# A change to a kernel

A Trainium2 kernel in raw Bass. Each change is traced through the code before it is run; then its result is given, and at the end why.

## The inputs

From the reference program:

~~~python
D_MODEL = 1024
BATCH = 1
SEQ = 1024
DEPTH = 1
DEC_BATCH = 8
DEC_SEQ = 1
PAST_LEN = 8192
PAGE_SIZE = 128
N_MEM = 256
POOL_WIDTH = D_MODEL // 2
POOL_WINDOWS = (2, 4, 8, 16)
N_POOL_GROUPS = len(POOL_WINDOWS)
POOL_GROUP = POOL_WIDTH // N_POOL_GROUPS
POOL_BUF = max(POOL_WINDOWS) - 1
MLSTM_HEADS = 4
MLSTM_WIDTH = D_MODEL
MLSTM_DH = MLSTM_WIDTH // MLSTM_HEADS
MLSTM_CHUNK = 64
XATTN_HEADS = 4
XATTN_WIDTH = D_MODEL // 2
XATTN_DH = XATTN_WIDTH // XATTN_HEADS
N_BRANCH = 3
D_FF = 4 * D_MODEL
N_IN = POOL_WIDTH + 4 * MLSTM_WIDTH + 2 * MLSTM_HEADS + XATTN_WIDTH + N_BRANCH * D_MODEL
EPS = 1e-6
NEG_INF = -1e30
kernel_name = 'hybrid_pool_mlstm_memxattn_decode_step'
_drawn_inputs = setup_inputs
def setup_inputs(seed: int = 0) -> dict:
    key = jax.random.key(seed)
    ks = jax.random.split(key, 32)
    f32 = jnp.float32
    def nrm(k, shape, scale):
        return jax.random.normal(k, shape, f32) * scale
    def gain(k, shape):
        return 1.0 + 0.05 * jax.random.normal(k, shape, f32)
    ig_bias = nrm(ks[14], (DEPTH, MLSTM_HEADS), 0.1)
    fg_bias = 3.0 + jnp.linspace(0.0, 3.0, MLSTM_HEADS, dtype=f32)[None, :] + nrm(ks[15], (DEPTH, MLSTM_HEADS), 0.1)
    return {
        'x_prompt': nrm(ks[0], (BATCH, SEQ, D_MODEL), 1.0),
        'x_sample': nrm(ks[1], (DEC_BATCH, DEC_SEQ, D_MODEL), 1.0),
        'mem_prompt': nrm(ks[2], (BATCH, N_MEM, D_MODEL), 1.0),
        'state_pool_buf': nrm(ks[3], (DEPTH, DEC_BATCH, POOL_BUF, POOL_WIDTH), 1.0),
        'state_mlstm_C': nrm(ks[4], (DEPTH, DEC_BATCH, MLSTM_HEADS, MLSTM_DH, MLSTM_DH), 0.1),
        'state_mlstm_n': nrm(ks[5], (DEPTH, DEC_BATCH, MLSTM_HEADS, MLSTM_DH), 0.1),
        'state_mlstm_m': nrm(ks[6], (DEPTH, DEC_BATCH, MLSTM_HEADS), 0.5),
        'cache_mem_k': nrm(ks[7], (DEPTH, DEC_BATCH, N_MEM, XATTN_HEADS, XATTN_DH), 1.0),
        'cache_mem_v': nrm(ks[8], (DEPTH, DEC_BATCH, N_MEM, XATTN_HEADS, XATTN_DH), 1.0),
        'g_pre_mix': gain(ks[9], (DEPTH, D_MODEL)),
        'w_in': nrm(ks[10], (DEPTH, D_MODEL, N_IN), D_MODEL ** -0.5),
        'b_if': jnp.concatenate([ig_bias, fg_bias], axis=-1),
        'w_pool': nrm(ks[11], (DEPTH, N_POOL_GROUPS, POOL_GROUP, POOL_GROUP), POOL_GROUP ** -0.5),
        'pool_scale': gain(ks[12], (DEPTH, POOL_WIDTH)),
        'g_mem': gain(ks[13], (DEPTH, D_MODEL)),
        'w_mem_kv': nrm(ks[16], (DEPTH, D_MODEL, 2 * XATTN_WIDTH), D_MODEL ** -0.5),
        'w_br_pool': nrm(ks[17], (DEPTH, POOL_WIDTH, D_MODEL), POOL_WIDTH ** -0.5),
        'w_br_mlstm': nrm(ks[18], (DEPTH, MLSTM_WIDTH, D_MODEL), MLSTM_WIDTH ** -0.5),
        'w_br_xattn': nrm(ks[19], (DEPTH, XATTN_WIDTH, D_MODEL), XATTN_WIDTH ** -0.5),
        'w_out': nrm(ks[20], (DEPTH, D_MODEL, D_MODEL), D_MODEL ** -0.5),
        'g_post_mix': gain(ks[21], (DEPTH, D_MODEL)),
        'g_pre_mlp': gain(ks[22], (DEPTH, D_MODEL)),
        'w_ff1': nrm(ks[23], (DEPTH, D_MODEL, D_FF), D_MODEL ** -0.5),
        'w_ff2': nrm(ks[24], (DEPTH, D_FF, D_MODEL), D_FF ** -0.5),
        'g_post_mlp': gain(ks[25], (DEPTH, D_MODEL)),
    }
def setup_inputs(seed=0):
    import zlib
    import numpy as np
    out = dict(_drawn_inputs(seed))
    spreads = {}
    factors = {}
    for name, (base, spread) in spreads.items():
        noise = np.random.default_rng([zlib.crc32(name.encode()), seed]).standard_normal(out[name].shape)
        drawn = base * np.exp(spread * noise) if base else spread * noise
        out[name] = __import__('jax').numpy.asarray(drawn.astype(out[name].dtype))
    for name, factor in factors.items():
        out[name] = (out[name] * factor).astype(out[name].dtype)
    return out
~~~

## The kernel

This version passes the check below. Parts that the changes do not touch are left out, as marked.

~~~python
import concourse.bass as bass
from concourse import mybir
from contextlib import ExitStack
F32 = mybir.dt.float32
F32R = mybir.dt.float32r
BF16 = mybir.dt.bfloat16
ACT = mybir.ActivationFunctionType
ALU = mybir.AluOpType
AX = mybir.AxisListType
P = 128
D = 1024
T = 1024
ND = 8
N = T + ND
# ... lines 15 to 17 left out
HEADS = 4
L = 128
NC = T // L
MEM = 256
# ... lines 22 to 30 left out
SLAB_MERGE = SLAB_HEAD + HEADS * SLABS_PER_HEAD
# ... lines 32 to 37 left out
UNIT_POOL = UNIT_HEAD + HEADS * UNITS_PER_HEAD
# ... lines 39 to 47 left out
def hybrid_layer(nc, w_stream, xT, memT, vecs, b_if, w_pool, poolbuf, stC, stn, stm, ckT, cv,
                 o_y, o_pool, o_C, o_m, o_kv, o_pool_s, o_C_s, o_n_s,
                 d_side, d_x1, d_qk, d_v, d_f):
    with ExitStack() as ctx:
        def sb(name, shape, dt=F32):
            return ctx.enter_context(nc.sbuf_tensor(name, shape, dt))
        def overlap(*groups):
            sizes = []
            made = []
            for group in groups:
                with ExitStack() as own:
                    made.append([own.enter_context(nc.sbuf_tensor(n, s, d)) for n, s, d in group])
                size = 0
                for _, s, d in group:
                    b = 2 if d == BF16 else 4
                    for e in s[1:]:
                        b *= e
                    size += -(-b // 32) * 32
                sizes.append(size)
# ... lines 67 to 77 stand in the diff
            [("x1_back", [P, KD, N], F32)],
            [("f0_hi", [P, KD, N], F32R), ("f0_lo", [P, KD, N], F32R)],
            [("_a1", [P, KD, N], F32), ("f0_raw", [P, KD, N], F32)])
        (acc,), (R, gf, gi, lf, bb, mm_, tg, wi_diag, mprev, wsel, mem_std) = overlap(
            [("acc", [P, KD, N], F32)],
            [("R", [P, N], F32), ("gf", [4, N], F32), ("gi", [4, N], F32), ("lf", [4, N], F32),
             ("bb", [4, N], F32), ("mm_", [4, N], F32), ("tg", [4, N], F32), ("wi_diag", [4, NC + 2 * ND, 4], F32), ("mprev", [4, NC + 1], F32),
             ("wsel", [4, NC + 2 * ND], F32), ("mem_std", [P, 2, MEM], F32)])
        ((q_h, k_h, kw_all, v_all, o_h, y_hi, y_lo, side_t, qs, ks, kw, SW, Cn, num,
          dC, qkb, dtmp, ns),
         (x_in, rstd0, rstd0b, sq0, mem_in, m_hi, m_lo),
         (yp_hi, yp_lo, yx_hi, yx_lo, gates),
         (_p0, _p1, win_a, win_b, pool_d, inv_count, bufT, wp,
          win_c, win_d, win_e, win_f),
         (_q0, bC_hi, bC_lo, zsq, wcA_hi, wcA_lo),
         (x_r,),
         (f1_hi, f1_lo),
         (_q1, fsq, frb),
         (_q2, bC_hraw, bC_raw, _q4, _q5, wcA_raw),
         (_q7, f1_raw)) = overlap(
# ... lines 98 to 103 left out
            [("x_in", [P, KD, N], F32), ("rstd0", [P, N], F32),
             ("rstd0b", [P, N], F32), ("sq0", [P, 2, N], F32), ("mem_in", [P, KD, MEM], F32),
             ("m_hi", [P, KD, MEM], F32R), ("m_lo", [P, KD, MEM], F32R)],
# ... lines 107 to 123 left out
        (w_raw,), (w_x_hi, w_x_lo) = overlap(
            [("w_raw", [P, 2, 1024], F32)],
            [("w_x_hi", [P, 1024], F32R), ("w_x_lo", [P, 1024], F32R)])
        w_hi = sb("w_hi", [P, 2, 1024], F32R)
        (w_lo,), (w_lo_raw,) = overlap([("w_lo", [P, 2, 1024], F32R)], [("w_lo_raw", [P, 2, 1024], F32)])
        vec = sb("vec", [P, 44])
        bif = sb("bif", [4, 2])
        ident = sb("ident", [P, P])
        mask = sb("mask", [P, P])
        A_m = sb("A_m", [P, NC, L])
        ones = sb("ones", [P, P])
        eps = sb("eps", [P, 1])
        (A_row, head_sel, cols, col, decays, dw, wv, qkd, dcol, rdiag, num_d, yd), (wcD_hi, wcD_lo), (_d0, wcD_raw) = overlap(
            [("A_row", [4, N], F32), ("head_sel", [4, P], F32), ("cols", [P, NC + 1, 4, 4], F32), ("col", [P, 5], F32),
             ("decays", [P, NC, 4], F32), ("dw", [P, 2, ND, 4], F32), ("wv", [P, 2, ND], F32), ("qkd", [ND, 512], F32),
             ("dcol", [ND, 8], F32), ("rdiag", [ND, ND], F32), ("num_d", [P, 2, ND], F32), ("yd", [P, 2, ND], F32)],
            [("wcD_hi", [P, 1024], F32R), ("wcD_lo", [P, 1024], F32R)],
            [("_d0", [P, 1024], F32), ("wcD_raw", [P, 1024], F32)])
        m_out = sb("m_out", [4, 1 + ND])
# ... lines 143 to 148 stand in the diff
            return ctx.enter_context(nc.semaphore(name))
        s_set_up = sem("set_up")
        s_const_loaded = sem("const_loaded")
        s_mem_loaded = sem("mem_loaded")
        s_slab_split = sem("slab_split")
        s_mem_norm = sem("mem_norm")
        s_mem_ready = sem("mem_ready")
        s_mem_taken = sem("mem_taken")
        s_memv_t = sem("memv_t")
        s_memv_taken = sem("memv_taken")
        s_kv_stored = sem("kv_stored")
        s_x_sq = sem("x_sq")
        s_x_sq_used = sem("x_sq_used")
        s_x_std = sem("x_std")
        s_x_h = sem("x_h")
        s_x_hi = sem("x_hi")
        s_x_lo = sem("x_lo")
        s_x_lo_pool = sem("x_lo_pool")
# ... lines 167 to 202 left out
        s_dve_step = sem("dve_step")
        s_u_loaded = sem("u_loaded")
        s_xq_loaded = sem("xq_loaded")
        s_pool_state_ready = sem("pool_state_ready")
        s_pool_d_ready = sem("pool_d_ready")
# ... lines 208 to 224 left out
        s_dsoftmax = sem("dsoftmax")
        s_dattn_split = sem("dattn_split")
        s_dkeys_used = sem("dkeys_used")
        s_dvalues_used = sem("dvalues_used")
        s_dvalues_taken = sem("dvalues_taken")
# ... lines 230 to 309 left out
        b_sum = [[b_room(f0_raw, p, s) for s in range(2)] for p in range(4)] + [[bC_raw[:, :, qt[s]] for s in range(2)]]\
# ... lines 311 to 368 left out
        f_raw = [f0_raw, f1_raw]
        f_hi = [f0_hi, f1_hi]
        f_lo = [f0_lo, f1_lo]
# ... lines 372 to 374 left out
        def _(sp):
            def slab(n, slot, split):
                if split is not None:
                    sp.wait_ge(s_slab_split, split)
                src = w_stream[n] if isinstance(n, int) else w_stream[bass.ds(n, 1)].rearrange("a p c -> (a p) c")
# ... lines 380 to 393 left out
            with sp.Fori(0, HEADS) as h:
# ... lines 395 to 397 left out
                with sp.Fori(0, NC // 2) as c2:
                    for e in range(2):
                        c = 2 * c2 + e
                        sp.wait_ge(s_dqk_stored, 16 * (h + 1))
                        sp.dma_start(dC[:, :, :], stC[bass.ds(h, 1), bass.ds(c, 1)].rearrange("a b p k c -> (a b p) k c"))\
                            .then_inc(s_dstate_loaded, 16)
                        sp.dma_start(qkb[:, :], d_qk[bass.ds(h, 1), bass.ds(c, 1)].rearrange("a b n -> (a b) n")
                                     .to_broadcast([P, 512])).then_inc(s_dstate_loaded, 16)
                        sp.wait_ge(s_dstate_step, 3 * (NC * h + c + 1))
                        sp.dma_start(o_C_s[bass.ds(h, 1), bass.ds(c, 1)].rearrange("a b p k c -> (a b p) k c"), dC[:, :, :])\
# ... lines 408 to 415 left out
            sp.wait_ge(s_group_ready[2], UNIT_HEAD + UNITS_PER_HEAD * (HEADS - 1) + 16)
            for k in range(4):
                sp.dma_start(u_pad[:, k, 16:16 + N], d_side[k]).then_inc(s_u_loaded, 16)
            for k in range(4):
                sp.dma_start(xq[:, k, :], d_side[4 + k]).then_inc(s_xq_loaded, 16)
            def cache(b, slot, values):
                src = (cv if values else ckT)[bass.ds(b, 1)].rearrange("a p k c -> (a p) (k c)")
                sp.dma_start(cache_t[:, slot, :], src).then_inc(s_cache_loaded[slot], 16)
            def keys(b):
                dst = (cache_t[:, 0, :], cache_t[:, 1, :], P_sb[:, :, :], PT_sb[:, :, :])[b % 4]
# ... lines 426 to 442 left out
            def pool_gates(j):
                for g in range(NG):
                    if not isinstance(j, int) or j:
                        sp.wait_ge(s_pool_added, NG * (j - 1) + g + 1)
                    sp.dma_start(gates[:, g, 0:2, :], d_side[bass.ds(8 + 3 * j, 2), :, tok[g]].rearrange("b p t -> p b t"))\
# ... lines 448 to 461 left out
            for c in range(NC):
                if c + 2 < ND:
                    sp.wait_ge(s_dvalues_used, c + 1)
# ... lines 465 to 534 left out
            for r in range(4):
# ... lines 536 to 540 left out
                sp.dma_start(f0_raw[:, 2 * r:2 * r + 2, :], d_f[2 * r:2 * r + 2].rearrange("a p t -> p a t"))\
# ... lines 542 to 545 left out
            for u in range(32):
# ... lines 547 to 555 left out
                if u == 24:
                    sp.wait_ge(s_group_ready[2], UNIT_FF + 24)
                    sp.wait_ge(s_x1_stored, 64)
                    sp.dma_start(x1_back[:, :, :], d_x1).then_inc(s_x3_loaded, 16)
                if u + 4 < 32:
                    w2_slab(u + 4)
            for g in range(NG):
                m = y_pool[g]
                sp.wait_ge(s_y_ready_pool, sum(y_pool[:g + 1]))
                sp.dma_start(o_y[:, 0:m, tok[g]], x1_back[:, 0:m, tok[g]]).then_inc(s_y_stored, 16)
                sp.wait_ge(s_y_ready, KD * (g + 1) - sum(y_pool[:g + 1]))
                sp.dma_start(o_y[:, m:KD, tok[g]], x1_back[:, m:KD, tok[g]]).then_inc(s_y_stored, 16)
            sp.wait_ge(s_y_stored, 16 * 2 * NG)
        @block.gpsimd
        def _(pool):
            for tile_, value in ((ident, 0.0), (mask, 0.0), (ones, 1.0), (eps, EPS)):
                pool.memset(tile_[:, :], value).then_inc(s_set_up, 1)
            pool.wait_ge(s_set_up, 4)
            pool.affine_select(out=ident[:, :], in_=ident[:, :], compare_op=ALU.not_equal, fill=1.0, base=0,
                               pattern=[[-1, P]], channel_multiplier=1).then_inc(s_set_up, 1)
            pool.affine_select(out=mask[:, :], in_=mask[:, :], compare_op=ALU.is_ge, fill=MASKED, base=0,
                               pattern=[[1, P]], channel_multiplier=-1).then_inc(s_set_up, 1)
            def split(n, slot, used=None, by_scalar=False):
                pool.wait_ge(s_slab_loaded[slot], 16 * (n // 2 + 1) if isinstance(n, int) else 8 * (n - slot) + 16)
                if used is not None:
                    pool.wait_ge(*used)
                if by_scalar:
                    pool.wait_ge(s_hi_made, n + 1)
                    pool.tensor_tensor(w_lo[:, slot, :], w_raw[:, slot, :], w_hi[:, slot, :].bitcast(F32), ALU.subtract)\
                        .then_inc(s_slab_split, 1)
                    return
                pool.tensor_tensor(w_hi[:, slot, :], w_raw[:, slot, :], ones[:, 0:1].to_broadcast([P, 1024]), ALU.mult).then_inc(s_hi_made, 1)
                pool.wait_ge(s_hi_made, n + 1)
# ... lines 589 to 594 stand in the diff
                    pool.wait_ge(s_x_hi, g * KD + k + 1)
                    pool.tensor_tensor(h_lo[:, k, tok[g]], x_in[:, k, tok[g]], h_hi[:, k, tok[g]].bitcast(F32), ALU.subtract)\
                        .then_inc(s_x_lo_pool, 1)
            split(1, 1)
            x_lo(0)
            pool.wait_ge(s_mem_norm, 5)
            pool.tensor_tensor(m_lo[:, :, :], mem_in[:, :, :], m_hi[:, :, :].bitcast(F32), ALU.subtract).then_inc(s_mem_norm, 1)
            x_lo(1)
            x_lo(2)
            for n in range(2, SLAB_HEAD):
                split(n, n % 2, by_scalar=True)
            for n in (SLAB_HEAD, SLAB_HEAD + 1):
                split(n, n % 2, (s_mem_ready, n - 2))
            pool.wait_ge(s_bcast_ready, 1)
            pool.memset(acc[:, :, :], 0.0).then_inc(s_cleared, 1)
            with pool.Fori(0, HEADS) as h:
                for j in range(2, SLABS_PER_HEAD + 2):
                    d = j - 2
                    units = d + 1 if d < 16 else 20 + 4 * (d - 16)
# ... lines 614 to 630 left out
            pool.wait_ge(s_xq_loaded, 64)
            for c in range(NC):
                if c:
                    pool.wait_ge(s_xbias_ready, c + 1)
                pool.tensor_copy(xs_t[:, :, :], xq[:, :, c * L:(c + 1) * L]).then_inc(s_xs_staged, 1)
# ... lines 636 to 722 left out
            for g in range(NG):
                for k in range(y_pool[g]):
                    pool.wait_ge(s_y_scaled, g * KD + k + 1)
                    pool.tensor_tensor(x1_back[:, k, tok[g]], x1_back[:, k, tok[g]], acc[:, k, tok[g]], ALU.add)\
                        .then_inc(s_y_ready_pool, 1)
        @block.tensor
        def _(pe):
# ... lines 730 to 751 left out
            pe.wait_ge(s_set_up, 4)
            pe.wait_ge(s_set_up, 6)
            for g in range(NG):
                if g == 1:
                    pe.wait_ge(s_mem_norm, 1)
                    for k in range(KD):
                        last = pe.matmul(b_U[:, 0:MEM], ones[:, :], mem_sq[:, k, :], start=k == 0, stop=k == 7)
                    last.then_inc(s_mem_norm, 1)
                for k in range(KD):
                    i = g * KD + k
                    pe.wait_ge(s_x_sq, i + 1)
                    pe.matmul((b_S, b_W, b_N)[g][:, 0:G], ones[:, :], sq_ring(i % 6), start=k == 0, stop=k == 7)\
# ... lines 764 to 769 left out
            def gate_tables():
                pe.wait_ge(s_gate_step, 6)
                for c in range(NC + 1):
                    w = L if c < NC else ND
                    b = (b_S, b_W, b_N)[c // 4]
                    last = pe.transpose(b[0:w, (c % 4) * P:(c % 4 + 1) * P], R[:, c * L:c * L + w], ident[:, :])
                    if c in (3, 7, 8):
                        last.then_inc(s_table_t, 1)
                pe.matmul(b_N[:, 256:352], ones[0:4, :], wi_diag[:, :, :].rearrange("p c h -> p (c h)"),
                          start=True, stop=True).then_inc(s_bcast_ready, 1)
            pe.wait_ge(s_mem_norm, 6)
            for n in range(8):
                if n == 7:
                    gate_tables()
                pe.wait_ge(s_slab_split, SLAB_MEM + n + 1)
                if n >= 2:
                    pe.wait_ge(s_mem_taken, n - 1)
                product((b_I, b_U)[n % 2][:, 0:MEM], [(a, b, m_hi[:, k, :], m_lo[:, k, :])
                        for k, (a, b) in enumerate(w_blocks((SLAB_MEM + n) % 2, KD, P, 0))]).then_inc(s_mem_ready, 1)
            pe.wait_ge(s_mem_taken, 8)
            for m in range(2):
                for j in range(4):
# ... lines 792 to 798 stand in the diff
                def transposes(src, ready, taken):
                    for r in range(4):
                        for c in (2 * r, 2 * r + 1):
                            for k in range(2):
                                last = pe.transpose(b_tr[r][:, (c % 2) * 256 + k * P:(c % 2) * 256 + (k + 1) * P],
                                                    src[:, k, c * L:(c + 1) * L], ident[:, :])
                        last.then_inc(ready, 1)
                for j in range(3):
                    h_unit(n0 + j, sl[j], t0 + j)
                for g in range(NG):
                    pe.wait_ge(s_group_free[g], t0 + 2)
                transposes(o_h, s_vT_ready, None)
                for j in range(3, 7):
                    h_unit(n0 + j, sl[j], t0 + j)
                for g in range(NG):
                    pe.wait_ge(s_group_free[g], t0 + 6)
                pe.wait_ge(s_vT_taken, 4 * h + 4)
                transposes(k_h, s_kT_ready, None)
                for i, src in enumerate((q_h, k_h)):
                    for k in range(2):
                        last = pe.transpose(b_U[0:ND, (2 * i + k) * P:(2 * i + k + 1) * P], src[:, k, T:N], ident[:, :])
# ... lines 820 to 824 left out
                for i, b in enumerate((b_W, b_N)):
# ... lines 826 to 829 left out
                with pe.Fori(0, NC // 2) as c2:
                    for e in range(2):
# ... lines 832 to 837 left out
                        for k in range(2):
                            last = pe.matmul(b_S[:, 0:L], ks[:, k, :], qs[:, k, :], start=k == 0, stop=k == 1)
# ... lines 840 to 843 left out
                        vc = v_all[:, bass.ds(c, 1), :].rearrange("p a n -> p (a n)")
                        pe.matmul(b_N[:, 0:257], SW[:, :], vc, start=True, stop=True)
# ... lines 846 to 848 left out
                        for k in range(2):
                            last = pe.matmul((b_U, b_W)[k][:, 0:257], kw[:, k * P:(k + 1) * P], vc, start=True, stop=True)
                        last.then_inc(s_update_ready, 1)
                        h_group(slot, 1, t)
                        pe.wait_ge(s_hn_ready, i1)
                        for k in range(2):
                            last = pe.transpose(b_S[:, P + k * P:P + (k + 1) * P], num[:, k * P:(k + 1) * P], ident[:, :])
                        last.then_inc(s_hT_ready, 1)
                        h_group(slot, 2, t)
                pe.wait_ge(s_dinv, 2 * h + 1)
                pe.wait_ge(s_dy_step, 4 * h + 1)
                pe.matmul(b_U[:, 0:ND], ones[0:ND, :], rdiag[:, :], start=True, stop=True).then_inc(s_dinv, 1)
                pe.wait_ge(s_y_step, 3 * (NC * h + NC))
                for j in range(8):
                    sj = 16 + j // 4
                    if j % 4 == 0:
                        pe.wait_ge(s_slab_split, n0 + sj + 1)
                    for g in range(NG):
                        if j == 0 and g == 2:
                            pe.wait_ge(s_dy_step, 4 * h + 4)
# ... lines 869 to 900 stand in the diff
                wb = w_blocks((SLAB_MERGE + e // 2) % 2, 4, 256, (e % 2) * P)
                group(g, UNIT_MERGE + 8 * branch + 4 * i + e,
                      [(*wb[k], hi[:, k, tok[g]], lo[:, k, tok[g]]) for k in range(4)])
            pe.wait_ge(s_kv_loaded, 32)
            with pe.Fori(0, 2) as i:
                for e in range(4):
                    c = 4 * i + e
                    pe.wait_ge(s_xs_staged, c + 1)
                    for hh in range(4):
                        last = pe.matmul((b_S, b_W)[hh // 2][:, (hh % 2) * MEM:(hh % 2 + 1) * MEM], xs_t[:, hh, :], kv_in[:, hh, :],
                                         start=True, stop=True)
                        if hh % 2:
                            last.then_inc(s_xscores_ready, 1)
                    merge_group(i, e, 0, 0, yp_hi, yp_lo)
                    merge_group(i, e, 1, 0, yp_hi, yp_lo)
                    merge_group(i, e, 2, 0, yp_hi, yp_lo)
                    pe.wait_ge(s_xprob_ready, c + 1)
                    for q in range(8):
                        last = pe.transpose((b_N, b_I)[q // 4][:, (q % 4) * P:(q % 4 + 1) * P],
                                            P_sb[:, q // 2, (q % 2) * P:(q % 2 + 1) * P], ident[:, :])
# ... lines 921 to 923 left out
                    for hh in range(4):
                        for m in range(2):
                            last = pe.matmul(b_S[:, hh:hh + 1], cache_t[:, e % 2, m * 512 + hh * P:m * 512 + (hh + 1) * P],
                                             dec_probs[:, bass.ds(m * 32 + hh * 8 + c, 1)], start=m == 0, stop=m == 1)
                    last.then_inc(s_dvalues_used, 1)
                    for hh in range(4):
                        if hh % 2 == 0:
                            pe.wait_ge(s_xprobT_taken, 2 * c + 1 + hh // 2)
                        for m in range(2):
                            last = pe.matmul(b_U[:, hh * P:(hh + 1) * P], v_in[:, m, hh * P:(hh + 1) * P], PT_sb[:, 2 * hh + m, :],
                                             start=m == 0, stop=m == 1)
                    last.then_inc(s_xo_ready, 1)
                    pe.wait_ge(s_dvalues_taken, c + 1)
            pe.wait_ge(s_xo_lo, NC - 1)
            with pe.Fori(0, 2) as i:
# ... lines 939 to 1015 left out
            for k in range(KD):
                pe.wait_ge((s_f_row_lo, s_f_row_lo_dve)[k % 2], k // 2 + 1)
                for u in range(2):
                    if k == 0:
                        pe.wait_ge(s_w2_lo, u + 1)
                    for g in range(NG):
# ... lines 1022 to 1026 left out
                        for i, (st, mv) in enumerate(((w2_hi[u], f0_hi), (w2_lo[u], f0_hi), (w2_hi[u], f0_lo))):
# ... lines 1028 to 1037 left out
            def f_mean(g):
                i = 15 + 4 * g
                pe.wait_ge(s_f_summed, f_sums(i))
                pe.matmul((b_I, b_U, b_S)[g][:, 0:G], ones[:, :], frb[:, tok[g]], start=True, stop=False)
                pe.wait_ge(s_f_squared, i + 1)
                pe.matmul((b_I, b_U, b_S)[g][:, 0:G], ones[:, :], fsq[:, i % 3, :], start=False, stop=True).then_inc(s_f_ssq, 1)
# ... lines 1044 to 1052 left out
        def _(act):
# ... lines 1054 to 1056 left out
            act.wait_ge(s_set_up, 4)
# ... lines 1058 to 1064 left out
            def x_std(g):
                act.wait_ge(s_x_sq_used, KD * (g + 1))
                act.activation(rstd0b[:, tok[g]], (b_S, b_W, b_N)[g][:, 0:G], ACT.Sqrt, scale=1.0 / D, bias=eps[:, 0:1]).then_inc(s_x_std, 1)
# ... lines 1068 to 1073 left out
            act.activation(mem_sq[:, :, :], mem_in[:, :, :], ACT.Square).then_inc(s_mem_norm, 1)
# ... lines 1075 to 1077 left out
            act.activation(mem_std[:, 0, :], b_U[:, 0:MEM], ACT.Sqrt, scale=1.0 / D, bias=eps[:, 0:1]).then_inc(s_mem_norm, 1)
# ... lines 1079 to 1095 left out
            def mem_taken(n):
                act.wait_ge(s_mem_ready, n + 1)
                act.activation(kvT[:, n, :], (b_I, b_U)[n % 2][:, 0:MEM], ACT.Copy).then_inc(s_mem_taken, 1)
# ... lines 1099 to 1119 left out
            for m in range(2):
                act.wait_ge(s_memv_t, m + 1)
                act.activation(v_tok[:, m, :], (b_I, b_U)[m][:, :], ACT.Copy).then_inc(s_memv_taken, 1)
# ... lines 1123 to 1125 left out
            with act.Fori(0, HEADS) as h:
# ... lines 1127 to 1133 left out
                for r in range(4):
                    act.wait_ge(s_vT_ready, 4 * h + r + 1)
                    act.activation(v_all[:, 2 * r:2 * r + 2, 0:256],
                                   (b_S, b_W, b_N, b_I)[r][:, :].rearrange("p (c n) -> p c n", c=2), ACT.Copy)\
# ... lines 1138 to 1144 left out
                for r in range(4):
                    act.wait_ge(s_kT_ready, 4 * h + r + 1)
                    act.activation(kw_all[:, 2 * r:2 * r + 2, :],
                                   (b_S, b_W, b_N, b_I)[r][:, :].rearrange("p (c n) -> p c n", c=2), ACT.Copy)\
                       .then_inc(s_kT_taken, 1)
                act.wait_ge(s_dqk_taken, h + 1)
                act.dma_start(d_qk[bass.ds(h, 1)].rearrange("a b n -> (a b) n"), qkd[:, :]).then_inc(s_dqk_stored, 16)
                for g in range(NG):
                    take(g, t0 + 7, o_h[:, 1, tok[g]], ACT.Sigmoid)
                with act.Fori(0, NC) as c:
# ... lines 1155 to 1157 left out
                    act.activation(SW[:, :], A_m[:, bass.ds(c, 1), :].rearrange("p c l -> p (c l)"), ACT.Exp, bias=col[:, B_:B_ + 1])\
# ... lines 1159 to 1166 left out
                    act.dma_start(d_side[bass.ds(NC * h + c, 1)].rearrange("a p n -> (a p) n"), side_t[:, :])\
                       .then_inc(s_spilled, 16)
                act.wait_ge(s_C_new, NC * (h + 1))
                act.dma_start(o_C[bass.ds(h, 1)].rearrange("a p k c -> (a p) k c"), Cn[:, :, :]).then_inc(s_C_stored, 16)
# ... lines 1171 to 1173 left out
            act.dma_start(o_pool, u_pad[:, :, 16 + T - 15:16 + T]).then_inc(s_pool_stored, 16)
# ... lines 1175 to 1182 left out
            act.activation(dec_exp[:, :], b_U[0:32, 0:MEM], ACT.Exp, bias=sm[0:32, 9:10], scale=X_SCALE,
                           accum_out=sm[0:32, 10:11]).then_inc(s_dsoftmax, 1)
# ... lines 1185 to 1188 left out
            with act.Fori(0, NC) as c:
                act.wait_ge(s_xbias_ready, c + 2)
                for hh in range(4):
                    act.activation(P_sb[:, hh, :], (b_S, b_W)[hh // 2][:, (hh % 2) * MEM:(hh % 2 + 1) * MEM], ACT.Exp,
                                   bias=sm[:, 4 + hh:5 + hh], scale=X_SCALE, accum_out=sm[:, 8 + hh:9 + hh]).then_inc(s_xexp_ready, 1)
# ... lines 1194 to 1196 left out
                for q, b in enumerate((b_N, b_I)):
# ... lines 1198 to 1201 left out
                act.activation(yx_hi[:, :, bass.ds(L * c, L)], b_U[:, :].rearrange("p (h t) -> p h t", h=4), ACT.Copy)\
                   .then_inc(s_xo_hi, 1)
            act.wait_ge(s_dvalues_taken, ND)
            act.activation(yx_hi[:, :, T:N], dec_out[:, :, :], ACT.Copy).then_inc(s_dattn_split, 1)
# ... lines 1206 to 1460 left out
            def f_root(g):
                root(frb[:, tok[g]], (b_I, b_U, b_S)[g][:, 0:G], s_f_ssq, g + 1, s_f_std)
# ... lines 1463 to 1484 left out
        def _(dve):
# ... lines 1486 to 1495 left out
            dve.wait_ge(s_set_up, 7)
            for g in range(NG):
                dve.wait_ge(s_x_std, g + 1)
                rstd = (b_S, b_W, b_N)[g][:, 0:G]
# ... lines 1500 to 1521 left out
            dve.tensor_tensor_scan(mm_[:, 0:T], lf[:, 0:T], gi[:, 0:T], 0.0, ALU.add, ALU.max)
            dve.memset(gf[:, :], 1.0)
            step(dve.tensor_tensor(tg[:, T:N], lf[:, T:N], m0[:, :], ALU.add))
            dve.tensor_tensor(mm_[:, T:N], tg[:, T:N], gi[:, T:N], ALU.max)
            step(dve.memset(gf[:, 0:T].rearrange("p (c l) -> p c l", l=L)[:, :, 0:1], 0.0))
            dve.tensor_copy(bb[:, T:N], lf[:, T:N])
            step(dve.tensor_tensor_scan(bb[:, 0:T], gf[:, 0:T], lf[:, 0:T], 0.0, ALU.mult, ALU.add))
            dve.memset(mprev[:, 0:1], 0.0)
            dve.tensor_copy(mprev[:, 1:NC + 1], mm_[:, L - 1:T:L])
            dve.tensor_copy(m_out[:, :], mm_[:, T - 1:N])
# ... lines 1532 to 1535 left out
            dve.tensor_tensor(chunks(tg[:, 0:T]), chunks(A_row[:, 0:T]),
                              mprev[:, 0:NC].unsqueeze(2).to_broadcast([4, NC, L]), ALU.add)
            dve.tensor_tensor(tg[:, T:N], A_row[:, T:N], m0[:, :], ALU.add)
            dve.tensor_tensor(chunks(lf[:, 0:T]), chunks(R[0:4, 0:T]),
                              chunks(A_row[:, 0:T])[:, :, L - 1:L].to_broadcast([4, NC, L]), ALU.add)
            dve.tensor_tensor(lf[:, T:N], R[0:4, T:N], A_row[:, T:N], ALU.add).then_inc(s_gate_step, 1)
            dve.wait_ge(s_gate_step, 5)
            dve.tensor_copy(wsel[:, 0:NC], R[32:36, L - 1:T:L])
            dve.tensor_copy(wsel[:, NC:NC + ND], R[64:68, T:N])
            step(dve.tensor_copy(wsel[:, NC + ND:NC + 2 * ND], R[32:36, T:N]))
            dve.tensor_tensor(wi_diag[:, :, :], wsel[:, :].unsqueeze(2).to_broadcast([4, NC + 2 * ND, 4]),
                              ident[0:4, 0:4].unsqueeze(1).to_broadcast([4, NC + 2 * ND, 4]), ALU.mult)\
               .then_inc(s_gate_step, 1)
            for i, b in enumerate((b_S, b_W, b_N)):
# ... lines 1550 to 1557 left out
            dve.tensor_copy(decays[:, :, :], b_N[:, 256:288].rearrange("p (c h) -> p c h", h=4))
            dve.tensor_copy(dw[:, :, :, :], b_N[:, 288:352].rearrange("p (w b h) -> p w b h", w=2, h=4))
            dve.wait_ge(s_kv_stored, 16)
            step(dve.memset(v_all[:, :, 256:257], 1.0))
            with dve.Fori(0, HEADS) as h:
# ... lines 1563 to 1571 left out
                dve.tensor_tensor(wv[:, :, :], o_h[:, :, T:N],
                                  dw[:, 0:1, :, bass.ds(h, 1)].rearrange("p w b h -> p (w h) b").to_broadcast([P, 2, ND]),
# ... lines 1574 to 1578 left out
                dve.tensor_copy(dcol[:, 0:4], cols[0:ND, NC, :, bass.ds(h, 1)].rearrange("p q h -> p (q h)"))
                dve.tensor_scalar(head_sel[:, :], ones[0:4, :], ident[0:4, bass.ds(h, 1)], None, ALU.mult)
                dve.wait_ge(s_dqk_ready, h1)
                dve.tensor_copy(qkd[:, :], b_U[0:ND, :]).then_inc(s_dqk_taken, 1)
                n_h = ns[:, bass.ds(256 * h, 256)]
# ... lines 1584 to 1601 left out
                dve.tensor_scalar(rdiag[:, :], ident[0:ND, 0:ND], dcol[:, 6:7], None, ALU.mult).then_inc(s_dinv, 1)
                dve.wait_ge(s_A_ready, h1)
                for i, b in enumerate((b_W, b_N)):
# ... lines 1605 to 1607 left out
                with dve.Fori(0, NC) as c:
                    i1 = NC * h + c + 1
                    cc = bass.ds(L * c, L)
                    dve.tensor_copy(col[:, 0:4], cols[:, bass.ds(c, 1), :, bass.ds(h, 1)].rearrange("p c q h -> p (c q h)"))
                    dve.tensor_copy(col[:, 4:5], decays[:, bass.ds(c, 1), bass.ds(h, 1)].rearrange("p c h -> p (c h)"))\
# ... lines 1613 to 1616 left out
                    dve.tensor_scalar(kw[:, :], kw_all[:, bass.ds(c, 1), :].rearrange("p c n -> p (c n)"),
# ... lines 1618 to 1620 left out
                    dve.tensor_tensor(SW[:, :], b_S[:, 0:L], SW[:, :], ALU.mult).then_inc(s_weighted_ready, 1)
                    dve.wait_ge(s_dstate_loaded, 32 * i1)
                    for k in range(2):
                        last = dve.tensor_scalar(dtmp[:, k, :], qkb[:, 256:512],
                                                 wv[:, k, bass.ds(c, 1)], None, ALU.mult)
                    last.then_inc(s_dstate_step, 1)
                    dve.wait_ge(s_dstate_step, 3 * i1 - 2)
                    stt(dC[:, :, :], dC[:, :, :],
                        dw[:, 1:2, bass.ds(c, 1), bass.ds(h, 1)].rearrange("p w b h -> p (w b h)"),
# ... lines 1630 to 1637 left out
                    dve.tensor_scalar(num_d[:, :, bass.ds(c, 1)].rearrange("p k b -> p (k b)"), den[:, 2:4], 1.0, None, ALU.mult)
                    dve.wait_ge(s_update_ready, i1)
                    for k in range(2):
                        last = stt(Cn[:, k, :], Cn[:, k, :], col[:, 4:5], (b_U, b_W)[k][:, 0:257], ALU.mult, ALU.add)
                    last.then_inc(s_C_new, 1)
                    dve.wait_ge(s_carried_scaled, i1)
                    dve.tensor_tensor(num[:, :], num[:, :], b_N[:, 0:257], ALU.add).then_inc(s_num_ready, 1)
# ... lines 1645 to 1653 left out
                    dve.tensor_tensor(dtmp[:, :, 0:L], b_S[:, P:P + 256].rearrange("p (k l) -> p k l", k=2), o_h[:, :, cc],
# ... lines 1655 to 1660 left out
                dve.tensor_tensor(yd[:, :, :], num_d[:, :, :], o_h[:, :, T:N], ALU.mult).then_inc(s_dy_step, 1)
                dve.wait_ge(s_dy_step, 4 * h + 1)
                dve.wait_ge(s_dinv, 2 * h + 2)
                for k in range(2):
                    last = dve.tensor_tensor(yd[:, k, :], yd[:, k, :], b_U[:, 0:ND], ALU.mult)
                last.then_inc(s_dy_step, 1)
                dve.wait_ge(s_dy_step, 4 * h + 2)
                dve.tensor_scalar(y_hi[:, :, T:N], yd[:, :, :], 1.0, None, ALU.mult).then_inc(s_dy_step, 1)
                dve.wait_ge(s_dy_step, 4 * h + 3)
                dve.tensor_tensor(y_lo[:, :, T:N], yd[:, :, :], y_hi[:, :, T:N].bitcast(F32), ALU.subtract)\
                   .then_inc(s_dy_step, 1)
                dve.wait_ge(s_cleared, 1)
                for j in range(8):
                    for g in range(NG):
                        dve.wait_ge(s_group_ready[g], t0 + 17 + j)
                        dve.tensor_tensor(acc[:, j, tok[g]], acc[:, j, tok[g]], bank[g][:, 0:G], ALU.add)\
                           .then_inc(s_group_free[g], 1)
                dve.wait_ge(s_C_stored, 16 * h1)
            dve.memset(u_pad[:, :, 0:16], 0.0)
            for win in (win_a, win_b, win_c, win_d, win_e, win_f):
# ... lines 1681 to 1686 stand in the diff
                for g in range(NG):
                    dve.wait_ge(s_pool_hi, NG * w + g + 1)
                    stt(yp_lo[:, w, tok[g]], bank[g][:, 0:G], vcol(V_POOL + w), yp_hi[:, w, tok[g]].bitcast(F32),
                        ALU.mult, ALU.subtract).then_inc(s_group_free[g], 1)
            dve.wait_ge(s_pool_in_loaded, 32)
            for w in range(4):
                win = 2 << w
                u = u_pad[:, w, :]
                dve.wait_ge(s_u_loaded, 64)
                src = u
                if w >= 2:
                    src = (win_c, win_f)[w - 2]
                    dve.wait_ge(s_window_step, (3, 7)[w - 2])
                for i in range(w + 1 if w < 2 else 0):
                    dst = (win_a, win_b)[i % 2]
                    step(dve.tensor_tensor(dst[:, 16:], src[:, 16:16 + N], src[:, 16 - (1 << i):16 + N - (1 << i)], ALU.add))
                    src = dst
                d = pool_d[:, w % 2, :]
                if w >= 2:
                    dve.wait_ge(s_group_ready[2], UNIT_POOL + w - 1)
                held = sm[:, ND * (w % 2):ND * (w % 2 + 1)]
                dve.tensor_reduce(held, bufT[:, w, :, 15 - (win - 1):15], axis=AX.X, op=ALU.add)
                step(stt(d, src[:, 16:], 1.0 / win, u[:, 16:], ALU.mult, ALU.subtract))
                dve.tensor_tensor(held, held, u[:, 16 + T:], ALU.add)
                step(dve.tensor_tensor(d[:, 0:win - 1], src[:, 16:16 + win - 1], inv_count[:, 0:win - 1], ALU.mult))
                dve.tensor_tensor(d[:, 0:win - 1], d[:, 0:win - 1], u[:, 16:16 + win - 1], ALU.subtract)
                stt(d[:, T:N], held, 1.0 / win, u[:, 16 + T:], ALU.mult, ALU.subtract).then_inc(s_pool_d_ready, 1)
                if w:
                    pool_lo(w - 1)
            po = win_a[:, 0:480].rearrange("p (k b j) -> p k b j", k=4, b=ND)
            for k in range(4):
# ... lines 1718 to 1732 stand in the diff
                c1 = c + 1
                for i in range(2):
                    dve.wait_ge(s_xscores_ready, 2 * c + 1 + i)
                    last = dve.tensor_reduce(sm[:, 2 * i:2 * i + 2], (b_S, b_W)[i][:, :].rearrange("p (h m) -> p h m", h=2),
                                             axis=AX.X, op=ALU.max)
                last.then_inc(s_xstep, 1)
                dve.wait_ge(s_xstep, 2 * c + 1)
                dve.tensor_scalar(sm[:, 4:8], sm[:, 0:4], -X_SCALE, None, ALU.mult).then_inc(s_xbias_ready, 1)
                dve.wait_ge(s_xexp_ready, 4 * c1)
                dve.reciprocal(sm[:, 12:16], sm[:, 8:12]).then_inc(s_xstep, 1)
                dve.wait_ge(s_xstep, 2 * c + 2)
                for hh in range(4):
                    last = dve.tensor_scalar(P_sb[:, hh, :], P_sb[:, hh, :], sm[:, 12 + hh:13 + hh], None, ALU.mult)
                last.then_inc(s_xprob_ready, 1)
# ... lines 1747 to 1759 stand in the diff
                    dve.tensor_tensor(a(g), a(g), gates[:, g, 0, :], ALU.add).then_inc(s_pool_added, 1)
                dve.wait_ge(s_xo_hi, c1)
                dve.tensor_tensor(yx_lo[:, :, cc], b_U[:, :].rearrange("p (h t) -> p h t", h=4),
                                  yx_hi[:, :, cc].bitcast(F32), ALU.subtract).then_inc(s_xo_lo, 1)
            dve.wait_ge(s_dattn_split, 1)
            dve.tensor_tensor(yx_lo[:, :, T:N], dec_out[:, :, :],
                              yx_hi[:, :, T:N].bitcast(F32), ALU.subtract).then_inc(s_dattn_split, 1)
            def merged_lo(j, g):
                dve.wait_ge(s_merged_hi, NG * j + g + 1)
                at = [t[:, bass.ds(j, 1), tok[g]].rearrange("p a t -> p (a t)") for t in (h_lo, acc, h_hi)]
                dve.tensor_tensor(at[0], at[1], at[2].bitcast(F32), ALU.subtract).then_inc(s_merged_lo, 1)
            with dve.Fori(0, 4) as i:
                for e in range(2):
                    j = 2 * i + e
                    slot = (2, 0)[e]
                    dve.wait_ge(s_xg_sig, j + 1)
                    def a(g):
                        return acc[:, bass.ds(j, 1), tok[g]].rearrange("p a t -> p (a t)")
# ... lines 1778 to 1925 left out
            for p in range(1, 8):
                if p < 7:
                    combine(PAIRS - 1, p, "dfe")
                if p > 3:
                    r = 2 * (p - 4) + 1
                    dve.wait_ge(s_f_row_hi, r + 1)
                    dve.tensor_tensor(f0_lo[:, r, :], f0_raw[:, r, :], f0_hi[:, r, :].bitcast(F32), ALU.subtract)\
# ... lines 1933 to 1953 left out
            def y_inverse(g):
                dve.wait_ge(s_f_std, g + 1)
                step(dve.reciprocal((b_I, b_U, b_S)[g][:, 0:G], frb[:, tok[g]]))
            def y_scale(g, ks):
                for k in ks:
                    stt(acc[:, k, tok[g]], acc[:, k, tok[g]], vcol(V_FF + k), (b_I, b_U, b_S)[g][:, 0:G], ALU.mult, ALU.mult)\
                        .then_inc(s_y_scaled, 1)
            def y_add(g):
                if g == 0:
                    dve.wait_ge(s_x3_loaded, 16)
                for k in range(y_pool[g], KD):
                    dve.wait_ge(s_y_scaled, g * KD + k + 1)
                    dve.tensor_tensor(x1_back[:, k, tok[g]], x1_back[:, k, tok[g]], acc[:, k, tok[g]], ALU.add).then_inc(s_y_ready, 1)
# ... lines 1967 to 1982 left out
def lay_out(inputs):
    import numpy as np
    def feat(a):
        return a.T.reshape(KD, P, a.shape[0]).transpose(1, 0, 2)
    def slab(w):
        return w.reshape(-1, P, w.shape[1]).transpose(1, 0, 2).reshape(P, 1024)
    def vector(v):
        return v.reshape(-1, P).T
# ... lines 1991 to 1999 left out
    for h in range(HEADS):
# ... lines 2001 to 2010 left out
    return {
# ... lines 2012 to 2015 left out
        "b_if": inputs["b_if"][0].reshape(2, 4).T,
# ... lines 2017 to 2020 left out
        "stm": inputs["state_mlstm_m"][0].T,
# ... lines 2022 to 2024 left out
def kernel(**inputs):
# ... lines 2026 to 2033 left out
    outs = {"o_y": (P, KD, N), "o_pool": (P, 4, 15), "o_C": (4, P, 2, 257), "o_m": (4, 1 + ND), "o_kv": (P, 8, MEM),
# ... lines 2035 to 2042 left out
    y = r["o_y"].transpose(1, 0, 2).reshape(D, N).T
# ... lines 2044 to 2046 left out
    kv = r["o_kv"].transpose(1, 0, 2).reshape(1024, MEM).T
    pool_s = r["o_pool_s"].reshape(P, 4, ND, 15).transpose(2, 3, 1, 0).reshape(1, ND, 15, 512)
    C_s = r["o_C_s"].transpose(1, 0, 3, 2, 4).reshape(1, ND, 4, 256, 256)
    out = (y[0:T].reshape(1, T, D), y[T:].reshape(ND, 1, D), pool_p, C_p, n_p, r["o_m"][:, 0].reshape(1, 1, 4),
           kv[:, 0:512].reshape(1, 1, MEM, 4, P), kv[:, 512:].reshape(1, 1, MEM, 4, P),
           pool_s, C_s, r["o_n_s"].reshape(1, ND, 4, 256), r["o_m"][:, 1:].T.reshape(1, ND, 4))
    return tuple(np.ascontiguousarray(a) for a in out)
~~~

## The check

Each version is built for the chip and then run in the instruction-level simulator with its race detector on. The run must end, and the outputs must be finite and agree with the reference within bounds. A version can fail by a data race, a semaphore race, a deadlock, NaN or inf, wrong values, a read of memory that it has not written, or a refusal by the build. The simulator fills memory that was never written with NaN and refuses most reads of bytes that still belong to an earlier tile.

## Change 1, to the kernel above

~~~diff
--- before.py
+++ after.py
@@ -67,11 +67,11 @@
             ctx.enter_context(nc.sbuf_tensor(f"room_{groups[0][0][0]}", [P, max(sizes) // 4], F32))
             return made
         (h_hi, h_lo), (u_pad, xq, kv_in, v_in, P_sb, PT_sb, cache_t, xs_t,
-                          dec_scores, dec_exp, dec_probs, dec_out), (mem_sq,), (x1_back,), (f0_hi, f0_lo), (_a1, f0_raw) = overlap(
+                          dec_exp, dec_probs, dec_out), (mem_sq,), (x1_back,), (f0_hi, f0_lo), (_a1, f0_raw) = overlap(
             [("h_hi", [P, KD, N], F32R), ("h_lo", [P, KD, N], F32R)],
             [("u_pad", [P, 4, 16 + N], F32), ("xq", [P, 4, N], F32), ("kv_in", [P, 4, MEM], F32),
              ("v_in", [P, 2, 512], F32), ("P_sb", [P, 4, MEM], F32), ("PT_sb", [P, 8, P], F32),
-             ("cache_t", [P, 2, 4 * MEM], F32), ("xs_t", [P, 4, P], F32), ("dec_scores", [P, 64], F32),
+             ("cache_t", [P, 2, 4 * MEM], F32), ("xs_t", [P, 4, P], F32),
              ("dec_exp", [32, MEM], F32), ("dec_probs", [P, 64], F32),
              ("dec_out", [P, 4, ND], F32)],
             [("mem_sq", [P, KD, MEM], F32)],
@@ -143,6 +143,7 @@
         m0 = sb("m0", [4, ND])
         den = sb("den", [P, 4])
         sm = sb("sm", [P, 16])
+        xq_rows = sb("xq_rows", [P, 32, 32])
         bank = [ctx.enter_context(nc.psum_tensor(f"bank{i}", [P, 512], F32)) for i in range(8)]
         b_S, b_W, b_N, b_I, b_U = bank[3:8]
         def sem(name):
@@ -589,6 +590,7 @@
                 pool.tensor_tensor(w_lo[:, slot, :], w_raw[:, slot, :], w_hi[:, slot, :].bitcast(F32), ALU.subtract)\
                     .then_inc(s_slab_split, 1)
             pool.memset(R[:, :], 0.0).then_inc(s_set_up, 1)
+            pool.memset(xq_rows[:, :, :], 0.0).then_inc(s_set_up, 1)
             split(0, 0)
             def x_lo(g):
                 for k in range(KD // 2):
@@ -792,7 +794,7 @@
                     last = pe.transpose((b_I, b_U)[m][:, j * P:(j + 1) * P], kvT[:, 4 + j, m * P:(m + 1) * P], ident[:, :])
                 last.then_inc(s_memv_t, 1)
             b_tr = (b_S, b_W, b_N, b_I)
-            with pe.Fori(0, HEADS) as h:
+            for h in range(HEADS):
                 n0 = SLAB_HEAD + SLABS_PER_HEAD * h
                 t0 = UNIT_HEAD + UNITS_PER_HEAD * h
                 sl = [(SLAB_HEAD + j) % 2 for j in range(SLABS_PER_HEAD)]
@@ -869,32 +871,25 @@
                         group(g, t0 + 16 + j, [(a, b, y_hi[:, k, tok[g]], y_lo[:, k, tok[g]])
                                                for k, (a, b) in enumerate(w_blocks(sl[sj], 2, 512, (j % 4) * P))])
             pe.wait_ge(s_pool_in_loaded, 32)
-            pe.wait_ge(s_xq_loaded, 64)
+            pe.wait_ge(s_dsoftmax, 1)
             for w in range(4):
                 pe.wait_ge(s_cache_loaded[w % 2], 32 * (w // 2 + 1))
                 for b in (2 * w, 2 * w + 1):
                     kb = (cache_t[:, 0, :], cache_t[:, 1, :], P_sb[:, :, :], PT_sb[:, :, :])[b % 4]
                     if b % 4 >= 2:
                         kb = kb.rearrange("p a b -> p (a b)")
-                    for m in range(2):
-                        for hh in range(4):
-                            last = pe.matmul(b_N[:, m * 32 + hh * 8 + b:m * 32 + hh * 8 + b + 1],
-                                             kb[:, hh * MEM + m * P:hh * MEM + (m + 1) * P],
-                                             xq[:, hh, T + b:T + b + 1], start=True, stop=True)
+                    for hh in range(4):
+                        last = pe.matmul(b_U[0:32, 0:MEM], xq_rows[:, 8 * hh + b, :], kb[:, hh * MEM:(hh + 1) * MEM],
+                                         start=b == 0 and hh == 0, stop=b == ND - 1 and hh == 3)
                     last.then_inc(s_dkeys_used, 1)
-                if w == 3:
-                    pe.wait_ge(s_dsoftmax, 1)
-                    for m in range(2):
-                        last = pe.transpose(b_U[0:32, m * P:(m + 1) * P], dec_scores[:, m * 32:(m + 1) * 32], ident[:, :])
-                    last.then_inc(s_dsoftmax, 1)
                 pe.wait_ge(s_pool_d_ready, w + 1)
                 for g in range(NG):
                     group(g, UNIT_POOL + w, [(wp[:, w, :], pool_d[:, w % 2, tok[g]])], False)
-            pe.wait_ge(s_dsoftmax, 4)
+            pe.wait_ge(s_dsoftmax, 3)
             for m in range(2):
                 last = pe.transpose(b_N[:, m * 32:(m + 1) * 32], dec_exp[:, m * P:(m + 1) * P], ident[0:32, 0:32])
             last.then_inc(s_dsoftmax, 1)
-            pe.wait_ge(s_dsoftmax, 6)
+            pe.wait_ge(s_dsoftmax, 5)
             def merge_group(i, e, g, branch, hi, lo):
                 if g == 0 and e % 2 == 0:
                     pe.wait_ge(s_slab_split, SLAB_MERGE + 4 * branch + 2 * i + e // 2 + 1)
@@ -1681,6 +1676,10 @@
                 last = dve.memset(win[:, 0:16], 0.0)
             last.then_inc(s_cleared, 1)
             dve.wait_ge(s_cleared, 2)
+            dve.wait_ge(s_set_up, 8)
+            dve.wait_ge(s_xq_loaded, 64)
+            dve.tensor_copy(xq_rows[:, :, :].rearrange("p a b -> p (a b)")[:, 0:1024:33].rearrange("p (h b) -> p h b", h=4),
+                            xq[:, :, T:N]).then_inc(s_dsoftmax, 1)
             for t in range(15):
                 dve.memset(inv_count[:, t:t + 1], 1.0 / (t + 1))
             def pool_lo(w):
@@ -1718,15 +1717,13 @@
                 dve.tensor_copy(po[:, k, :, 0:14], bufT[:, k, :, 1:15])
             dve.tensor_copy(po[:, :, :, 14], u_pad[:, :, 16 + T:16 + N]).then_inc(s_pool_state_ready, 1)
             dve.wait_ge(s_dkeys_used, ND)
-            dve.tensor_copy(dec_scores[:, :], b_N[:, 0:64]).then_inc(s_dsoftmax, 1)
-            dve.wait_ge(s_dsoftmax, 2)
             step(dve.tensor_reduce(sm[0:32, 8:9], b_U[0:32, 0:MEM], axis=AX.X, op=ALU.max))
             dve.tensor_scalar(sm[0:32, 9:10], sm[0:32, 8:9], -X_SCALE, None, ALU.mult).then_inc(s_xbias_ready, 1)
-            dve.wait_ge(s_dsoftmax, 3)
+            dve.wait_ge(s_dsoftmax, 2)
             step(dve.reciprocal(sm[0:32, 11:12], sm[0:32, 10:11]))
             dve.tensor_scalar(dec_exp[:, :], dec_exp[:, :], sm[0:32, 11:12], None, ALU.mult).then_inc(s_dsoftmax, 1)
             pool_lo(3)
-            dve.wait_ge(s_dsoftmax, 5)
+            dve.wait_ge(s_dsoftmax, 4)
             dve.tensor_copy(dec_probs[:, :], b_N[:, 0:64]).then_inc(s_dsoftmax, 1)
             with dve.Fori(0, NC) as c:
                 cc = bass.ds(L * c, L)
@@ -1747,13 +1744,14 @@
                 def a(g):
                     return acc[:, bass.ds(c, 1), tok[g]].rearrange("p a t -> p (a t)")
                 for g in range(NG):
+                    if g == 2:
+                        dve.wait_ge(s_dvalues_used, c1)
+                        dve.tensor_scalar(dec_out[:, :, bass.ds(c, 1)].rearrange("p h b -> p (h b)"), b_S[:, 0:4], 1.0, None, ALU.mult)\
+                           .then_inc(s_dvalues_taken, 1)
                     dve.wait_ge(s_g_sig, NG * c + g + 1)
                     dve.tensor_tensor(a(g), a(g), gates[:, g, 1, :], ALU.mult).then_inc(s_acc_gated, 1)
                     dve.wait_ge(s_group_ready[g], UNIT_MERGE + c + 1)
                     dve.tensor_tensor(gates[:, g, 0, :], bank[g][:, 0:G], gates[:, g, 0, :], ALU.mult).then_inc(s_group_free[g], 1)
-                dve.wait_ge(s_dvalues_used, c1)
-                dve.tensor_scalar(dec_out[:, :, bass.ds(c, 1)].rearrange("p h b -> p (h b)"), b_S[:, 0:4], 1.0, None, ALU.mult)\
-                   .then_inc(s_dvalues_taken, 1)
                 for g in range(NG):
                     dve.wait_ge(s_acc_gated, NG * c + g + 1)
                     dve.wait_ge(s_group_free[g], UNIT_MERGE + c + 1)
~~~

### Trace

**Step 1. Inventory.**
- Hunk 1: `dec_scores` leaves the second group of the `h_hi` room; `dec_exp`, `dec_probs` and `dec_out` move down 256 bytes.
- Hunk 2: new `xq_rows` [128, 32, 32] F32, 4096 bytes per partition.
- Hunk 3: Pool memset of `xq_rows`, one more increment of `s_set_up`.
- Hunk 4: PE head loop becomes a Python `range`.
- Hunk 5: PE decode scores go to `b_U[0:32, 0:256]` as one chain. The transposes are gone, and the `s_dsoftmax` waits are renumbered.
- Hunk 6: DVE copies `xq[:, :, T:N]` onto the diagonal of `xq_rows` and increments `s_dsoftmax`.
- Hunk 7: DVE drops the `dec_scores` copy and renumbers its waits.
- Hunk 8: DVE evacuates `b_S[:, 0:4]` before g == 2 instead of after the gate loop.

**Step 2. Space.** Does 4096 bytes still fit? The first room is 66048 and `acc` is 33024. The `q_h` room has names whose shapes are left out, with `x_in` giving at least 33024+4128+4128+8256+8192+16384 = 74112. Four weight-sized rooms (`w_raw`, `w_hi`, `w_lo`, `wcD`) add 32768. The remaining tensors (`vec`, `bif`, `ident`, `mask`, `A_m`, `ones`, `eps`, `m_out`, `m0`, `den`, `sm`) add about 6080. That makes at least 212032 before the change and 216128 after it. The Trainium skill's SBUF page gives 224 KiB (229376) active and about 208 KiB (212992) once descriptor scratch is taken.

This needs care. The head group, estimated from use, has seven tensors near 8.2 KiB, `side_t` 4128, `ns` 4096, three of 1024, `dC`, `Cn` and `dtmp` near 2.1 KiB each, `qkb` 2048, and `num` and `SW` near 1.6 KiB together. That is about 78.8 KiB-thousand bytes, above 74112. The earlier version would then stand near 216.7 thousand bytes, already past 212992, and it builds. The effective limit must therefore be above that figure. The new sum, near 220.8 thousand, lies under 229376. The exact limit and the left-out shapes are unseen, so some risk remains.

**Step 3. `s_set_up`.** Increments in Pool order are four memsets (4), two affine_selects (6), `R` (7) and `xq_rows` (8). Can a wait for 7 be met by the wrong increment? All come from one in-order queue, and `xq_rows` follows `R`. PE's waits of 4 and 6, ACT's 4 and DVE's 7 keep their meaning. DVE's `wait_ge(s_set_up, 8)` covers the new memset, before it overwrites the diagonal.

**Step 4. The diagonal copy.** The slice `0:1024:33` names 0, 33, …, 1023, since 31·33 = 1023, so it has 32 elements. The existing `mm_[:, L - 1:T:L]` (127 to 1023 step 128) fills eight columns, so the end rounds up; 1024/33 rounds up to 32. Split as h=4, b=8, element (h, b) is at 33·(8h+b), which is row 8h+b, column 8h+b. The source `xq[:, :, T:N]` is [128, 4, 8]. Both sides are F32 in SBUF, legal on DVE. `wait_ge(s_xq_loaded, 64)` covers the four loads.

**Step 5. Can DVE's new wait deadlock?** SP issues the `xq` loads after `s_group_ready[2]` reaches unit 16 of the last head and after the u loads. DVE already needed `s_u_loaded` 64 soon afterwards. PE's `wait_ge(s_dsoftmax, 1)` comes after its head loop, and DVE's path to the copy needs only that loop, `s_C_stored`, Pool's clear and the loads. Nothing there awaits the PE decode section.

**Step 6. The new chain.** For b=0, hh=0 the stationary is `xq_rows[:, 0, :]`, [128, 32], and the moving operand is `kb[:, 0:256]`. The output is [32, 256], 1 KiB in one bank. `start` is true there only. At b=3, hh=2, row 19 holds the query in column 19, so output row 19 gains q·k and all others gain zero. At b=7, hh=3, row 31 closes with `stop`. The score row is 8hh+b, the same row the old transpose gave for column hh·8+b. Keys are finite, so zero products stay zero.

Does something clear the bits of `b_U` mid-chain? The PSUM page limits a start's clearing to its own bank and quadrants. The interleaved `group` calls use `bank[g]`, g = 0..2, as their DVE consumers show, and `b_U` is bank 7. The partial sums survive.

**Step 7. `b_U` ownership.** The last head's latest readers are the DVE update at c = 7 and the `yd` multiply by `b_U[:, 0:ND]`. Both precede DVE's copy, and PE waits for that copy's increment. This also orders PE's read of `xq_rows` after Pool's memset, through DVE. Afterwards `wait_ge(s_dkeys_used, ND)` demands the eighth increment, attached to the final matmul, before `tensor_reduce` reads the bank. ACT's Exp reads it with a bias made after that; its own wait is in left-out lines that the change does not touch. PE writes `b_U` again only after `s_dsoftmax` 5.

**Step 8. `s_dsoftmax` count.** DVE copy 1, ACT Exp 2, DVE scaling of `dec_exp` 3, PE transposes 4, DVE `dec_probs` 5. Waits are PE 1, DVE 2, PE 3, DVE 4, PE 5. Each value has a single producer, serialised by the previous one. The removed `s_xq_loaded` wait on PE covered direct `xq` reads; PE now reads only `xq_rows` and `xs_t`, and Pool waits 64 itself before staging.

**Step 9. `b_N`.** The old score writes are gone. The transposes write columns 0:64 after 3, and DVE reads after 4. There is no earlier live reader, as the head loop has ended.

**Step 10. Unrolled heads.** With h = 0, 1, 2, 3, `n0`, `t0` and waits such as `2 * h + 1` are plain integers. `sl` uses the head-independent parity it used before. The inner `c2` loop remains, so `c` is still an expression and `bass.ds(c, 1)` serves. `h_unit` and `h_group` are left out; the printed callers pass the same numbers.

**Step 11. The moved evacuation.** Could DVE block PE? At c = 0, DVE finishes g = 0 and 1, then waits `s_dvalues_used` 1. PE must finish `merge_group` 2, get `s_xprob_ready` (already signalled by DVE), transpose, and run the values. Group 2 needs bank 2 freed from an earlier unit, already done. At c = 4, bank 2 was freed in DVE's iteration 3, and value slab 4 was released by `s_dvalues_used` 3. At c = 7 there is no further load. SP's next gates wait on `s_pool_added`, but DVE at c uses gates loaded from iteration c−1. No cycle appears in printed lines; PE lines 921–923 are left out.

Is `b_S` stable? PE rewrites it only after `s_dvalues_taken` reaches c+1, which this same instruction increments. `dec_out` column c keeps its value, and the final ACT copy still waits for ND.

**Step 12. Weighing.** No fault was found. The riskiest new access is the long-lived accumulation in `b_U`, closed by `pe.wait_ge(s_dsoftmax, 1)` before it and `dve.wait_ge(s_dkeys_used, ND)` after it. The remaining doubt is the 4096 bytes of space. The forecast is that the version should pass.

Verdict before the run: it passes the check (chance of passing: 86 in 100).

### Result

The version failed with a data race.

~~~text
RaceCondition: Single-core race (core 0)
WRITE(sm) without proper synchronization with prior op READ(sm) which is DVE instruction #1110, but this WRITE is only synchronized with DVE instructions through #1108.
Prior Instruction I-15960 : DVE TensorScalarPtr out=[dt.float32@pool_d_set+2056:[[2064, 128], [1, 8]]] in=[dt.float32@sm_set+8:[[16, 128], [1, 8]], 0.0625, dt.float32@u_pad_set+4184:[[4192, 128], [1, 8]]] op0=AluOpType.mult reverse0=False op1=AluOpType.subtract reverse1=False apply_transpose=False is_tensor_scalar_addr=False is_scalar_tensor_tensor=True is_tensor_tensor_scan=False negate_second_output=False  update:S[pool_d_ready]++1
Current Instruction I-15973 : DVE TensorReduce wait:S[dkeys_used]>=8 out=[dt.float32@sm_set+8:[[16, 32], [1, 1]]] in=[dt.float32@bank7_set:[[512, 32], [1, 256]]] op=AluOpType.max axis=AxisListType.X  update:S[dve_step]++1
~~~

## Trying a fix

No step of the trace covers `sm`. The current instruction, waiting `dkeys_used` >= 8, is the maximum written to `sm[0:32, 8:9]`. The prior one, #1110, reads eight columns from `sm_set+8`: factor 0.0625 is 1/16, so it is w = 3's last `stt`, with `held = sm[:, 8:16]`. PE's eighth key increment in w = 3 follows its wait for only three `s_pool_d_ready`, so it does not cover #1110. DVE is synchronised only through #1108, which fits w = 3's last `step`. The removed `dve.wait_ge(s_dsoftmax, 2)` had covered #1110: PE's transpose waited for the `dec_scores` copy, which DVE issued after that read. A repair that keeps these bytes of `sm` must order the read before the maximum. The read already increments `s_pool_d_ready` to 4, so waiting for that restores the order without the removed copy.

~~~diff
--- before.py
+++ after.py
@@ -1718,4 +1718,5 @@
             dve.tensor_copy(po[:, :, :, 14], u_pad[:, :, 16 + T:16 + N]).then_inc(s_pool_state_ready, 1)
             dve.wait_ge(s_dkeys_used, ND)
+            dve.wait_ge(s_pool_d_ready, 4)
             step(dve.tensor_reduce(sm[0:32, 8:9], b_U[0:32, 0:MEM], axis=AX.X, op=ALU.max))
             dve.tensor_scalar(sm[0:32, 9:10], sm[0:32, 8:9], -X_SCALE, None, ALU.mult).then_inc(s_xbias_ready, 1)
~~~

The four printed increments of `s_pool_d_ready`, one per w, all precede the new wait in DVE's own queue, so 4 means that #1110 is complete and no deadlock follows. The later writes to `sm` columns 9 to 11 follow the maximum. No space or semaphore count changes. The w = 2 and w = 3 reuse of `held` is already ordered through `s_group_ready[2]`. The remaining risk is a later fault, likely in ACT's left-out waits or the moved evacuation. Chance of passing: 87 in 100.

The patched version passed the check.

The pass confirms that #1110 now completes before `sm` is overwritten. `dve.wait_ge(s_pool_d_ready, 4)` awaits that reader's own increment, so it makes the order that the check found missing; the patched version was not run on a chip. It gives up no part of the change: the single score chain in `b_U` and the removed transposes stay. The space estimate is confirmed only as far as fitting.

## Why change 1 failed

The rule is the message's: a write must be synchronised with the prior read of the same bytes, and DVE's queue order alone does not satisfy the race detector.

On a chip harm is unlikely (not run). The Trainium skill's VectorE page holds the next op until the pipeline empties, but adds that a next op that is not held starts earlier. For read-after-write, it found one intervening DVE op enough, and `pool_lo(2)` and the `po` copies intervene.

The trace in hindsight. The forecast before the change was run was wrong. Step 7 checked `wait_ge(s_dkeys_used, ND)` only for the bank that the `tensor_reduce` reads. Step 8 checked that the renumbered `s_dsoftmax` values had single producers. It did not ask what else the removed `dve.wait_ge(s_dsoftmax, 2)` had ordered. No step visited the reduce's output, `sm[0:32, 8:9]`. Step 12 therefore ranked the wrong access as riskiest.

Step 2 estimated the head group from shapes that are not printed and inferred a limit from the estimate. Its lower bound of 212032 bytes does recount, but the limit was not established. The allocation did fit: the simulator ran the failing version as far as the race, and the patched version passed with the same tensors.

To carry over. When a change removes a wait, check the outputs as well as the inputs of every later instruction that the wait ordered: find the earlier readers and writers of the bytes it writes and the earlier writers of the bytes it reads, those on the same engine included, and name the synchronisation that still orders each of them.
